# A change to a kernel

A Trainium2 kernel in raw Bass. Each change is traced through the code before it is run; then its result is given, and at the end why.

## The inputs

From the reference program:

~~~python
D_MODEL = 1024
BATCH = 1
SEQ = 256
DEPTH = 4
N_MIXERS = 3
FOX_HEADS = 16
FOX_HEAD_DIM = D_MODEL // FOX_HEADS
Q_BLOCK = 128
S5_GROUP = 16
S5_GROUPS = D_MODEL // S5_GROUP
S5_STATE = 64
SCAN_CHUNK = 128
POOL_WINDOWS = (2, 4, 8, 16)
POOL_GROUP = D_MODEL // len(POOL_WINDOWS)
D_FF = ((8 * D_MODEL + 3 * 256 - 1) // (3 * 256)) * 256
DN_ALPHA = (2.0 * DEPTH) ** 0.25
DN_BETA = (8.0 * DEPTH) ** -0.25
LN_EPS = 1e-5
N_FOX = (DEPTH + 2) // 3
N_S5 = (DEPTH + 1) // 3
N_POOL = DEPTH // 3
kernel_name = "fox_s5_pool_interleaved_deepnorm"
_drawn_inputs = setup_inputs
def setup_inputs(seed: int = 0) -> dict:
    key = jax.random.key(seed)
    ks = jax.random.split(key, 32)
    f32 = jnp.float32
    def nrm(k, shape, sc):
        return jax.random.normal(k, shape, f32) * sc
    d = D_MODEL
    a_im_base = math.pi * jnp.arange(S5_STATE, dtype=f32)
    return {
        "x": nrm(ks[0], (BATCH, SEQ, d), 1.0),
        "ln_g": 1.0 + nrm(ks[1], (DEPTH, 2, d), 0.02),
        "ln_b": nrm(ks[2], (DEPTH, 2, d), 0.02),
        "fox_w_qkv": nrm(ks[3], (N_FOX, d, 3 * d), d ** -0.5),
        "fox_w_f": nrm(ks[4], (N_FOX, d, FOX_HEADS), 0.1 * d ** -0.5),
        "fox_b_f": jax.random.uniform(ks[5], (N_FOX, FOX_HEADS), f32, 1.0, 6.0),
        "fox_w_o": nrm(ks[6], (N_FOX, d, d), DN_BETA * d ** -0.5),
        "s5_w_in": nrm(ks[7], (N_S5, d, d), d ** -0.5),
        "s5_a_re": -0.5 + nrm(ks[8], (N_S5, S5_GROUPS, S5_STATE), 0.01),
        "s5_a_im": a_im_base + nrm(ks[9], (N_S5, S5_GROUPS, S5_STATE), 0.01),
        "s5_log_dt": jax.random.uniform(ks[10], (N_S5, S5_GROUPS), f32, math.log(1e-3), math.log(1e-1)),
        "s5_b_re": nrm(ks[11], (N_S5, S5_GROUPS, S5_STATE, S5_GROUP), (2 * S5_GROUP) ** -0.5),
        "s5_b_im": nrm(ks[12], (N_S5, S5_GROUPS, S5_STATE, S5_GROUP), (2 * S5_GROUP) ** -0.5),
        "s5_c_re": nrm(ks[13], (N_S5, S5_GROUPS, S5_GROUP, S5_STATE), S5_STATE ** -0.5),
        "s5_c_im": nrm(ks[14], (N_S5, S5_GROUPS, S5_GROUP, S5_STATE), S5_STATE ** -0.5),
        "s5_d": nrm(ks[15], (N_S5, d), 1.0),
        "s5_w_glu": nrm(ks[16], (N_S5, d, 2 * d), DN_BETA * d ** -0.5),
        "s5_b_glu": nrm(ks[17], (N_S5, 2 * d), 0.02),
        "pool_w_in": nrm(ks[18], (N_POOL, d, d), d ** -0.5),
        "pool_w_grp": nrm(ks[19], (N_POOL, len(POOL_WINDOWS), POOL_GROUP, POOL_GROUP), POOL_GROUP ** -0.5),
        "pool_scale": 1.0 + nrm(ks[20], (N_POOL, d), 0.02),
        "pool_w_out": nrm(ks[21], (N_POOL, d, d), DN_BETA * d ** -0.5),
        "ffn_w1": nrm(ks[22], (DEPTH, d, D_FF), d ** -0.5),
        "ffn_w3": nrm(ks[23], (DEPTH, d, D_FF), d ** -0.5),
        "ffn_w2": nrm(ks[24], (DEPTH, D_FF, d), DN_BETA * D_FF ** -0.5),
    }
def setup_inputs(seed=0):
    import zlib
    import numpy as np
    out = dict(_drawn_inputs(seed))
    spreads = {}
    factors = {'fox_w_f': 37.087,
     's5_a_re': 64.0,
     's5_a_im': 64.0,
     's5_log_dt': 64.0,
     's5_b_re': 64.0,
     's5_b_im': 64.0,
     's5_c_re': 64.0,
     's5_c_im': 64.0,
     's5_b_glu': 28.294,
     'pool_scale': 76.324}
    for name, (base, spread) in spreads.items():
        noise = np.random.default_rng([zlib.crc32(name.encode()), seed]).standard_normal(out[name].shape)
        drawn = base * np.exp(spread * noise) if base else spread * noise
        out[name] = __import__('jax').numpy.asarray(drawn.astype(out[name].dtype))
    for name, factor in factors.items():
        out[name] = (out[name] * factor).astype(out[name].dtype)
    return out
~~~

## The kernel

This version passes the check below. Parts that the changes do not touch are left out, as marked.

~~~python
from contextlib import ExitStack
import numpy as np
import concourse.bass as bass
from concourse import mybir
F32 = mybir.dt.float32
F32R = mybir.dt.float32r
I32 = mybir.dt.int32
ALU = mybir.AluOpType
ACT = mybir.ActivationFunctionType
AX_X = mybir.AxisListType.X
P = 128
SEQ = 256
D = 1024
KC = D // P
TM = SEQ // P
HALF = 512
DEPTH = 4
D_FF = 2816
FCH = D_FF // P
HEADS, HD = 16, 64
PAIRS = HEADS // 2
# ... lines 22 to 25 left out
ALPHA = (2.0 * DEPTH) ** 0.25
# ... lines 27 to 30 left out
T_FOX = KC + 2 * PAIRS + KC
T_S5 = KC + 2 * KC
T_POOL = KC + 2 + KC
T_FFN = 3 * FCH
MIXERS = ("fox", "s5", "pool", "fox")
MIX_TILES = {"fox": T_FOX, "s5": T_S5, "pool": T_POOL}
C_ID = 0
# ... lines 38 to 41 left out
C_NSGN = C_SGN + 1
C_EPS = C_NSGN + 1
C_ID16 = C_EPS + 1
C_INV = C_ID16 + GC
C_N = C_INV + 4 * 16
# ... lines 47 to 65 left out
def build(nc, t, layers=DEPTH, last_ffn=True):
# ... lines 67 to 72 left out
    n_ln = 2 * layers
    with ExitStack() as ctx:
        def sb(name, shape, dt=F32):
            return ctx.enter_context(nc.sbuf_tensor(name, shape, dt))
        def sem(name):
            return ctx.enter_context(nc.semaphore(name))
        bank = [ctx.enter_context(nc.psum_tensor(f"bank{i}", [P, HALF], F32)) for i in range(8)]
        cst = sb("cst", [P, C_N])
# ... lines 81 to 83 left out
        x_tm = sb("x_tm", [P, TM, D])
        with ExitStack() as inner:
            xhi = inner.enter_context(nc.sbuf_tensor("xhi", [P, KC, SEQ], F32R))
            xlo = inner.enter_context(nc.sbuf_tensor("xlo", [P, KC, SEQ], F32R))
        toepA = sb("toepA", [P, GROUPS // 2, P])
        silu = sb("silu", [P, SEQ])
        hval = sb("hval", [P, SEQ])
        with ExitStack() as inner:
            hhi = inner.enter_context(nc.sbuf_tensor("hhi", [P, 2, SEQ], F32R))
# ... lines 93 to 100 stand in the diff
        with ExitStack() as inner:
            inner.enter_context(nc.sbuf_tensor("below_h3", [P, D + HALF], F32))
            h3hi = inner.enter_context(nc.sbuf_tensor("h3hi", [P, SEQ], F32R))
            h3lo = inner.enter_context(nc.sbuf_tensor("h3lo", [P, SEQ], F32R))
        slot = [sb(f"slot{i}", [P, 2 * D]) for i in range(5)]
        def h_buf(c):
            return (hhi[:, c % 2, :], hlo[:, c % 2, :]) if c < FCH - 1 else (h3hi[:, :], h3lo[:, :])
        smx = sb("smx", [P, 2, 8])
        wf = sb("wf", [P, 2, KC, HEADS])
# ... lines 110 to 116 left out
        def overlay(*specs):
            with ExitStack() as inner:
                return [inner.enter_context(nc.sbuf_tensor(n, s, d)) for n, s, d in specs]
# ... lines 120 to 123 left out
        qa, ka, vt, sc, pT, zg, ones = overlay(
            ("qa", [KQ, HEADS, SEQ], F32), ("ka", [KQ, HEADS, SEQ], F32), ("vt", [P, TM, D], F32),
            ("sc", [P, 2, 3 * P], F32), ("pT", [P, 2, 3 * P], F32), ("zg", [HEADS, 4, SEQ], F32), ("ones", [HEADS, SEQ], F32))
        BT = sb("BT", [P, GROUPS, P])
        CT = sb("CT", [P, GROUPS, STEP, GC])
        ones_row = prm[0:1, 0:2, :].rearrange("p a g -> p (a g)")
        bglu = BT[0:1, 48:64, :].rearrange("p g n -> p (g n)")
        dec = BT[:, 0:16, :].rearrange("p g n -> p (g n)")
        def toep_of(g):
            return toepA[:, g, :] if g < GROUPS // 2 else BT[:, g - GROUPS // 4, :]
        res = slot[0][:, :].rearrange("p (m d) -> p m d", m=TM)
        xval = slot[4][:, :].rearrange("p (b c) -> p b c", b=4)
        gb = slot[2][:, :].rearrange("p (k d) -> p k d", k=2)
        raw_landed = [sem(f"raw_landed{i}") for i in range(RAW)]
        w_hi, w_lo, w_used = sem("w_hi"), sem("w_lo"), sem("w_used")
        small_landed = sem("small_landed")
# ... lines 140 to 145 stand in the diff
        xnT_ready, xhi_ready, xT_ready = sem("xnT_ready"), sem("xhi_ready"), sem("xT_ready")
        gb_landed, x_ready = sem("gb_landed"), sem("x_ready")
        silu_ready = sem("silu_ready")
        h_ready, hhi_ready, hlo_ready = sem("h_ready"), sem("hhi_ready"), sem("hlo_ready")
        dve_own, act_own, pool_own = sem("dve_own"), sem("act_own"), sem("pool_own")
        stored = sem("stored")
        gate_ps, gate_z, gate_l, ka_rows, qa_rows = sem("gate_ps"), sem("gate_z"), sem("gate_l"), sem("ka_rows"), sem("qa_rows")
        v_sb, q_sb, k_sb = sem("v_sb"), sem("q_sb"), sem("k_sb")
        s_ps, s_sb, e_sb, p_sb = sem("s_ps"), sem("s_sb"), sem("e_sb"), sem("p_sb")
        pT_ps, pT_sb, o_ps, ohi_sb, olo_sb = sem("pT_ps"), sem("pT_sb"), sem("o_ps"), sem("ohi_sb"), sem("olo_sb")
        prm_act, prm_dve = sem("prm_act"), sem("prm_dve")
        lam_ready, zz_ready, bc_scaled, b0_copied, turns = sem("lam_ready"), sem("zz_ready"), sem("bc_scaled"), sem("b0_copied"), sem("turns")
        wb_ps, bt_sb, bt_made, m_ps, m_sb, m_d, m_st, zero_st, tables = (
            sem(n) for n in ("wb_ps", "bt_sb", "bt_made", "m_ps", "m_sb", "m_d", "m_st", "zero_st", "tables"))
        u_ps, ug0_sb, ug1_sb = sem("u_ps"), sem("ug0_sb"), sem("ug1_sb")
        tp_ld = [sem(f"tp_ld{j}") for j in range(4)]
        u0_sb, u1_sb, uT_ps, uT_sb = sem("u0_sb"), sem("u1_sb"), sem("uT_ps"), sem("uT_sb")
        u2_ld = [sem("u2_ld0"), sem("u2_ld1")]
        st_ps, st_sb, sw_ps, rot_sb, g_sb, gw_ps, hs_sb = (sem(n) for n in ("st_ps", "st_sb", "sw_ps", "rot_sb", "g_sb", "gw_ps", "hs_sb"))
        y_ps, y_sb, yT_ps, yhi_sb, ylo_sb = (sem(n) for n in ("y_ps", "y_sb", "yT_ps", "yhi_sb", "ylo_sb"))
        glu_ps, sig_sb = sem("glu_ps"), sem("sig_sb")
        pads_zero = sem("pads_zero")
        pu_sb, pm_sb, phi_sb, plo_sb = sem("pu_sb"), sem("pm_sb"), sem("phi_sb"), sem("plo_sb")
        pg_ps, zhi_sb, zlo_sb = sem("pg_ps"), sem("zhi_sb"), sem("zlo_sb")
        ident = cst[:, C_ID:C_ID + P]
# ... lines 171 to 199 left out
        def _(sp):
            sp.dma_start(x_tm[:, :, :], t["x"].rearrange("(m p) d -> p m d", m=TM)).then_inc(x_landed, 16)
            for dst, src in FIRST:
                sp.dma_start(dst, src).then_inc(small_landed, 16)
            for c in range(RAW):
                sp.dma_start(raw[:, c, :], t["w"][c]).then_inc(raw_landed[c], 16)
            for dst, src in LATER:
                sp.dma_start(dst, src).then_inc(later_landed, 16)
            def toep_load(j):
                dst = toepA[:, 16 * j:16 * j + 16, :] if j < 2 else BT[:, 16 * (j - 1):16 * (j - 1) + 16, :]
                sp.dma_start(dst, t["toep"][:, j * 2 * D:(j + 1) * 2 * D].rearrange("p (g n) -> p g n", g=16)).then_inc(tp_ld[j], 16)
# ... lines 211 to 214 left out
            def toep_moves(T0):
                sp.wait_ge(m_st, 16 * 64)
                sp.wait_ge(w_used, T0 + KC)
# ... lines 218 to 235 left out
            for c in range(RAW, n_tiles):
                sp.wait_ge(w_lo, c - RAW + 1)
                if T1 <= c < T1 + KC:
                    h, k = (c - T1) // 4, T1 + 2 * ((c - T1) % 4)
                    sp.dma_start(raw[:, c % RAW, :].rearrange("p (k d) -> p k d", k=2),
                                 t["w"][k:k + 2, :, h * HALF:(h + 1) * HALF].rearrange("k p d -> p k d")).then_inc(raw_landed[c % RAW], 16)
# ... lines 242 to 249 left out
        def _(pool):
# ... lines 251 to 258 left out
            def step(ins):
                own[0] += 1
                ins.then_inc(pool_own, 1)
                pool.wait_ge(pool_own, own[0])
# ... lines 263 to 271 left out
            def s5_parameters():
# ... lines 273 to 305 left out
                nc.gpsimd.memset(r(31)[:, 0:1], 0.0).then_inc(lam_ready, 1)
            def s5_turns():
                pool.wait_ge(xT_ready, 8)
# ... lines 309 to 326 left out
            for l in range(layers):
                kind = MIXERS[l]
                if kind == "fox":
                    if l > 0:
                        pool.wait_ge(x_ready, TM * 2 * l)
# ... lines 332 to 337 left out
                for k in range(2):
                    if kind == "s5" and k == 0:
                        pool.wait_ge(y_ps, 4)
                    if n > 0:
                        pool.wait_ge(x_ready, TM * n)
                    for q in range(2):
                        pool.dma_start(gb[:, q, :], t["ln_row"][q, n].partition_broadcast(P)).then_inc(gb_landed, 16)
# ... lines 345 to 357 left out
        def _(act):
            nxt = [0]
            own = [0]
            def step(ins):
                own[0] += 1
                ins.then_inc(act_own, 1)
                act.wait_ge(act_own, own[0])
            def hi(c):
                act.wait_ge(raw_landed[c % RAW], 16 * (c // RAW + 1))
                if c >= SPL:
                    act.wait_ge(w_used, c - SPL + 1)
                nc.scalar.activation(whi[:, c % SPL, :], raw[:, c % RAW, :], ACT.Copy).then_inc(w_hi, 1)
            def hi_to(c):
                while nxt[0] <= min(c, n_tiles - 1):
                    hi(nxt[0])
                    nxt[0] += 1
# ... lines 374 to 403 stand in the diff
                def chunk(c):
                    t0 = T0 + 3 * c
                    hi(t0 + 2)
                    act.wait_ge(w_used, t0 + (0 if c else 1))
# ... lines 408 to 410 left out
                    nc.scalar.activation(h_buf(c)[0], hval[:, :], ACT.Copy).then_inc(hhi_ready, 1)
# ... lines 412 to 414 left out
                def bt_block(b):
                    for i in range(2):
                        act.wait_ge(wb_ps, 2 * b + i + 1)
                        nc.scalar.copy(BT[:, 8 * b + 4 * i:8 * b + 4 * i + 4, :], bank[6 + i][:, :].rearrange("p (g n) -> p g n", g=4)).then_inc(bt_sb, 1)
                def m_half(h):
                    for i in range(2):
                        act.wait_ge(m_ps, 2 * h + i + 1)
                        nc.scalar.copy(Msb[h][:, 4 * i:4 * i + 4, :], bank[6 + i][:, :].rearrange("p (g n) -> p g n", g=4)).then_inc(m_sb, 1)
                s5_here = l == 0 and layers > 1
                for c in range(FCH - 1):
                    chunk(c)
                    if s5_here and c == 1:
                        act.wait_ge(bc_scaled, 1)
                        nc.scalar.copy(BTs[:, :, STEP - 1, :], BA).then_inc(b0_copied, 1)
# ... lines 429 to 433 left out
                act.wait_ge(w_used, T0 + 3 * c - 1)
                nc.scalar.activation(silu[:, :], bank[4][:, 0:SEQ], ACT.Silu).then_inc(silu_ready, 1)
                act.wait_ge(h_ready, E0 + c + 1)
                nc.scalar.activation(h_buf(c)[0], hval[:, :], ACT.Copy).then_inc(hhi_ready, 1)
                hi(T0 + T_FFN - 1)
# ... lines 439 to 444 stand in the diff
                act.wait_ge(gate_z, f + 1)
                step(nc.scalar.activation(zg[:, 2, :], zg[:, 1, :], ACT.Exp, scale=-1.0))
                nc.scalar.activation(zg[:, 2, :], zg[:, 2, :], ACT.Ln, bias=1.0).then_inc(gate_l, 1)
                for c in range(KC):
                    hi_to(T0 + c + 2)
                if l == 0 and layers > 1:
                    act.wait_ge(prm_dve, 1)
                    nc.scalar.activation(slot[0][:, 6 * GROUPS:8 * GROUPS], slot[0][:, 4 * GROUPS:6 * GROUPS], ACT.Sin).then_inc(prm_act, 1)
                for j in range(2):
                    act.wait_ge(w_used, T0 + KC)
                    nc.scalar.copy(vt[:, 0, j * HALF:(j + 1) * HALF], bank[j][:, :]).then_inc(v_sb, 1)
                E1 = PAIRS * f
                E2 = HEADS * f
                for j in range(PAIRS + 2):
# ... lines 459 to 461 left out
                    if j < PAIRS:
                        act.wait_ge(w_used, tq + 1)
                        for s in range(2):
                            nc.scalar.copy(qa[0:HD, 2 * j + s, :], bank[4][s * HD:(s + 1) * HD, 0:SEQ]).then_inc(q_sb, 1)
                        hi_to(tq + 3)
                    if j >= 2:
                        for s in range(2):
# ... lines 469 to 471 left out
                            nc.scalar.copy(pT[:, s, :], bank[s][:, 0:3 * P]).then_inc(pT_sb, 1)
                    if 1 <= j <= PAIRS:
                        for s in range(2):
                            act.wait_ge(s_sb, E2 + 2 * (j - 1) + s + 1)
                            nc.scalar.activation(sc[:, s, 0:P], sc[:, s, 0:P], ACT.Exp, scale=0.125,
                                                 bias=smx[:, s, 2:3], accum_out=smx[:, s, 4:5])
                            nc.scalar.activation(sc[:, s, P:3 * P], sc[:, s, P:3 * P], ACT.Exp, scale=0.125,
                                                 bias=smx[:, s, 3:4], accum_out=smx[:, s, 5:6]).then_inc(e_sb, 1)
# ... lines 480 to 486 stand in the diff
                def u_out(h):
                    act.wait_ge(u_ps, h + 1)
                    nc.scalar.copy(u_tm[:, 0, h * HALF:(h + 1) * HALF], bank[2 * h][:, :]).then_inc(u0_sb, 1)
# ... lines 490 to 492 left out
                def u_grouped(h):
                    act.wait_ge(u2_ld[h], 16 * 4)
                    q = slice(64 * h, 64 * h + 64)
                    nc.scalar.copy(Ugs[q, 0:8, :, :], U2s[q, 0:8, :, :]).then_inc(ug0_sb, 1)
                def u_turned(j):
                    act.wait_ge(uT_ps, j + 1)
                    nc.scalar.copy(Ust[:, 16 * j:16 * j + 16, :], bank[4 + j][:, :].rearrange("p (g n) -> p g n", g=16)).then_inc(uT_sb, 1)
                def states(j):
                    act.wait_ge(st_ps, j + 1)
                    nc.scalar.copy(Ssb[:, 16 * j:16 * j + 16, :], bank[j][:, :].rearrange("p (g n) -> p g n", g=16)).then_inc(st_sb, 1)
# ... lines 503 to 511 left out
                act.wait_ge(x_ready, TM * 2 * l)
# ... lines 513 to 540 left out
                for j in range(2):
                    for c in range(KC):
                        hi_to(min(T0 + KC + j * KC + c + 2, T0 + T_S5))
                    for m in range(TM):
                        if m == 0:
                            act.wait_ge(glu_ps, j + 1)
                        else:
                            act.wait_ge(w_used, T0 + KC + (j + 1) * KC)
                        nc.scalar.activation(slot[1][:, (2 * j + m) * HALF:(2 * j + m + 1) * HALF], bank[4 - 4 * j + 2 * m + 1][:, :], ACT.Sigmoid).then_inc(sig_sb, 1)
            def poolmix(l):
# ... lines 551 to 553 left out
                for c in range(KC):
                    hi_to(T0 + c + 2)
                    act.wait_ge(w_used, T0 + c + 1)
                    if c >= 2:
                        act.wait_ge(pm_sb, c - 1)
                    nc.scalar.copy(ub[c % 2][:, PADT:], bank[c % 2][:, 0:SEQ]).then_inc(pu_sb, 1)
                    if c >= 1:
                        act.wait_ge(pm_sb, c)
                        nc.scalar.copy(ohi[:, c - 1, :], slot[3][:, ((c - 1) % 2) * SEQ:((c - 1) % 2 + 1) * SEQ]).then_inc(phi_sb, 1)
                act.wait_ge(pm_sb, KC)
                nc.scalar.copy(ohi[:, KC - 1, :], slot[3][:, ((KC - 1) % 2) * SEQ:((KC - 1) % 2 + 1) * SEQ]).then_inc(phi_sb, 1)
                for c in range(2):
                    hi_to(T0 + KC + c + 2)
                    for e in range(4):
                        q = 4 * c + e
                        if e < 3:
                            act.wait_ge(pg_ps, 3 * c + e + 1)
# ... lines 571 to 577 stand in the diff
            n = 0
            f = 0
            for l in range(layers):
                kind = MIXERS[l]
# ... lines 582 to 584 left out
                elif kind == "s5":
# ... lines 586 to 593 left out
            for m in range(TM):
                act.wait_ge(x_ready, TM * (n_ln - 1) + m + 1)
                act.dma_start(t["out"][m * P:(m + 1) * P, :], x_tm[:, m, :]).then_inc(stored, 16)
            act.wait_ge(stored, 16 * TM)
        @block.vector
        def _(dve):
# ... lines 600 to 602 left out
            def step(ins):
                own[0] += 1
                ins.then_inc(dve_own, 1)
                dve.wait_ge(dve_own, own[0])
            def mark(ins):
                own[0] += 1
                ins.then_inc(dve_own, 1)
            def marked():
                dve.wait_ge(dve_own, own[0])
            def lo(c):
                dve.wait_ge(w_hi, c + 1)
                V.tensor_tensor(wlo[:, c % SPL, :], raw[:, c % RAW, :], whi[:, c % SPL, :].bitcast(F32), ALU.subtract).then_inc(w_lo, 1)
            def lo_to(c):
                while nxt[0] <= min(c, n_tiles - 1):
                    lo(nxt[0])
                    nxt[0] += 1
            def residual(n, m, j, src):
# ... lines 620 to 632 stand in the diff
                    V.tensor_tensor(x_tm[:, m, :], x_tm[:, m, :], gb[:, 1, :], ALU.add).then_inc(x_ready, 1)
            def mean_rstd(n, m):
# ... lines 635 to 691 stand in the diff
                n = 2 * l
                tables_here = l == 0 and layers > 1
                piece = [0]
                def table_piece():
# ... lines 696 to 698 left out
                def gate(c):
                    dve.wait_ge(silu_ready, E0 + c + 1)
                    dve.wait_ge(w_used, T0 + 3 * c + (2 if c == 0 else 0 if c == FCH - 1 else 1))
                    V.tensor_tensor(hval[:, :], bank[5][:, 0:SEQ], silu[:, :], ALU.mult).then_inc(h_ready, 1)
                def gate_lo(c):
                    dve.wait_ge(hhi_ready, E0 + c + 1)
                    V.tensor_tensor(h_buf(c)[1], hval[:, :], h_buf(c)[0].bitcast(F32), ALU.subtract).then_inc(hlo_ready, 1)
# ... lines 706 to 721 left out
                lo_to(T0 + 1)
                for c in range(FCH - 1):
                    chunk(c)
                gate(FCH - 1)
                gate_lo(FCH - 1)
                lo(T0 + T_FFN - 1)
# ... lines 728 to 733 stand in the diff
                lo_to(T0 + 2)
                dve.wait_ge(gate_ps, f + 1)
                step(V.tensor_scalar(zg[:, 0, :], bank[3][0:HEADS, 0:SEQ], bf[:, f:f + 1], None, ALU.add))
                step(V.tensor_scalar(zg[:, 3, :], zg[:, 0, :], -1.0, None, ALU.mult))
# ... lines 738 to 741 left out
                step(V.scalar_tensor_tensor(zg[:, 1, :], zg[:, 2, :], 8.0, zg[:, 3, :], ALU.mult, ALU.add))
# ... lines 743 to 750 left out
                dve.wait_ge(w_used, T0 + KC)
                for j in range(2):
                    V.tensor_copy(vt[:, 1, j * HALF:(j + 1) * HALF], bank[2 + j][:, :]).then_inc(v_sb, 1)
                for j in range(PAIRS + 2):
# ... lines 755 to 763 left out
                    if j < PAIRS:
                        dve.wait_ge(w_used, tq + 2)
# ... lines 766 to 768 left out
                    if 1 <= j <= PAIRS:
                        for s in range(2):
# ... lines 771 to 773 left out
                            V.tensor_tensor_reduce(sc[:, s, 0:P], bank[6 + s][:, 0:P], cst[:, C_MASK + P:C_MASK + 2 * P], 1.0, NEG,
                                                   ALU.add, ALU.max, smx[:, s, 0:1])
                            step(V.tensor_tensor_reduce(sc[:, s, P:3 * P], bank[6 + s][:, P:3 * P], cst[:, C_MASK:C_MASK + 2 * P], 1.0, NEG,
                                                        ALU.add, ALU.max, smx[:, s, 1:2]))
                            V.tensor_scalar(smx[:, s, 2:4], smx[:, s, 0:2], -0.125, None, ALU.mult).then_inc(s_sb, 1)
                    if j >= 2:
# ... lines 780 to 786 stand in the diff
                step(V.tensor_scalar(a, x, 1.4426950408889634, MAGIC, ALU.mult, ALU.add))
                step(V.tensor_scalar(a, a, MAGIC, None, ALU.subtract))
                step(V.tensor_scalar(a, a, -127.0, 128.0, ALU.max, ALU.min))
                step(V.scalar_tensor_tensor(b, a, -LN2_HI, x, ALU.mult, ALU.add))
                step(V.scalar_tensor_tensor(b, a, -LN2_LO, b, ALU.mult, ALU.add))
                step(V.tensor_scalar(ci.bitcast(I32), a, 127.0, float(1 << 23), ALU.add, ALU.mult))
# ... lines 793 to 831 left out
            def s5_scale(part):
# ... lines 833 to 846 left out
                if part == 3:
                    marked()
                    TT(BA, BA, wA, ALU.add).then_inc(bc_scaled, 1)
# ... lines 850 to 906 left out
            def s5(l, n):
# ... lines 908 to 916 left out
                def turned(j):
# ... lines 918 to 924 left out
                    V.tensor_tensor_scan(slot[3][:, c], dec[:, c], rotq, 0.0, ALU.mult, ALU.add).then_inc(g_sb, 1)
                    dve.wait_ge(g_sb, j + 1)
                def turned_back(j):
# ... lines 928 to 933 left out
                    V.tensor_tensor(Hs[:, q, 1:NBLK], rot3[:, :, 0:NBLK - 1], tmp3[:, :, 0:NBLK - 1], ALU.add).then_inc(hs_sb, 1)
                    dve.wait_ge(hs_sb, j + 1)
                def y_lo(b):
                    dve.wait_ge(yhi_sb, b + 1)
                    V.tensor_tensor(olo[:, b, :].rearrange("p (n s) -> p n s", s=STEP),
                                    ytbank[b][:, 0:SEQ].rearrange("p (s n) -> p n s", s=STEP),
                                    ohi[:, b, :].rearrange("p (n s) -> p n s", s=STEP).bitcast(F32), ALU.subtract).then_inc(ylo_sb, 1)
# ... lines 941 to 943 left out
                dve.wait_ge(x_ready, TM * 2 * l)
# ... lines 945 to 969 left out
                def glu(m, j):
                    dve.wait_ge(sig_sb, 2 * j + m + 1)
                    q = slice((2 * j + m) * HALF, (2 * j + m + 1) * HALF)
                    step(V.tensor_tensor(slot[3][:, q], bank[4 - 4 * j + 2 * m][:, :], slot[1][:, q], ALU.mult))
                    return slot[3][:, q]
# ... lines 975 to 981 left out
            def poolmix(l):
# ... lines 983 to 985 left out
                for c in range(KC):
# ... lines 987 to 1006 left out
                    V.tensor_tensor(pm[:, 0:r], pm[:, 0:r], u[:, PADT:PADT + r], ALU.subtract).then_inc(pm_sb, 1)
                    if c >= 1:
                        dve.wait_ge(phi_sb, c)
                        V.tensor_tensor(olo[:, c - 1, :], slot[3][:, ((c - 1) % 2) * SEQ:((c - 1) % 2 + 1) * SEQ], ohi[:, c - 1, :].bitcast(F32), ALU.subtract).then_inc(plo_sb, 1)
                c = KC
                dve.wait_ge(phi_sb, c)
                V.tensor_tensor(olo[:, c - 1, :], slot[3][:, ((c - 1) % 2) * SEQ:((c - 1) % 2 + 1) * SEQ], ohi[:, c - 1, :].bitcast(F32), ALU.subtract).then_inc(plo_sb, 1)
                for c in range(2):
                    lo_to(T0 + KC + c + 2)
                    for e in range(4):
# ... lines 1017 to 1023 stand in the diff
            n = 0
            f = 0
            for l in range(layers):
                kind = MIXERS[l]
                glu = None
# ... lines 1029 to 1031 left out
                elif kind == "s5":
                    glu = s5(l, n)
# ... lines 1034 to 1041 left out
        def _(pe):
            mm = nc.tensor.matmul
            def x_split(n, kc):
                if n is not None and kc % 2 == 0:
                    pe.wait_ge(xT_ready, 4 * n + kc // 2 + 1)
# ... lines 1047 to 1057 left out
            def tm(c, a_hi, a_lo, banks, first, last, done=None):
                s = c % SPL
                for m in range(TM):
                    cols = slice(m * P, (m + 1) * P)
# ... lines 1062 to 1070 left out
            def tm_end(acts, ready):
                def product(i, b, lo_act, lo_w, stop=False):
                    c, a_hi, a_lo = acts[i]
                    cols, half = slice(b // 2 * P, (b // 2 + 1) * P), slice(b % 2 * HALF, (b % 2 + 1) * HALF)
                    return mm(bank[b][:, :], (a_lo if lo_act else a_hi)[:, cols], (wlo if lo_w else whi)[:, c % SPL, half], start=False, stop=stop)
                def all3(i, b):
                    product(i, b, False, False)
                    product(i, b, False, True)
                    return product(i, b, True, False, i == 2)
                ready(0)
                all3(0, 0)
                ready(1)
                all3(1, 0)
                all3(0, 1)
                all3(1, 1)
                ready(2)
                for b in range(2):
                    product(2, b, False, False)
# ... lines 1089 to 1111 stand in the diff
                acc = bank[0:4]
                def up(c):
                    t0 = T0 + (0 if c == 0 else 3 * c - 2 if c == FCH - 1 else 3 * c - 1)
                    pe.wait_ge(w_lo, t0 + 1)
                    if E0 + c >= 1:
                        pe.wait_ge(silu_ready, E0 + c)
                    ins = fm(t0, bank[4][:, 0:SEQ], xhi, xlo, n=None if c else n)
                    used(ins)
# ... lines 1120 to 1164 left out
                t, h = T0 + T_FFN - 3, FCH - 3
# ... lines 1166 to 1169 left out
            def fox(l, f, n):
                T0 = starts[l]
                E1, E2 = PAIRS * f, HEADS * f
                for kc in range(KC):
                    b = kc // 2
                    if kc % 2 == 0:
                        pe.wait_ge(xval_ready[b % 2], 2 * n + b // 2 + 1)
                    ins = mm(bank[3][0:HEADS, 0:SEQ], wf[:, f, kc, :], xval[:, kc // 2, (kc % 2) * SEQ:(kc % 2 + 1) * SEQ], start=(kc == 0), stop=(kc == KC - 1))
                ins.then_inc(gate_ps, 1)
                for c in range(KC):
                    pe.wait_ge(w_lo, T0 + c + 1)
                    x_split(n, c)
                    def logits_read(m, ins):
                        if m == 0:
                            pe.wait_ge(gate_z, f + 1)
                    used(tm(T0 + c, xhi[:, c, :], xlo[:, c, :], bank[0:4], c == 0, c == KC - 1, logits_read if c == 0 else None))
                for j in range(PAIRS + 2):
# ... lines 1187 to 1220 left out
                    if j >= 2:
# ... lines 1222 to 1224 left out
                        for s in range(2):
                            h = 2 * (j - 2) + s
                            pe.wait_ge(pT_sb, E2 + h + 1)
                            dst = slice(s * HD, (s + 1) * HD)
# ... lines 1229 to 1232 left out
                pe.wait_ge(olo_sb, E1 + PAIRS)
# ... lines 1234 to 1238 left out
            def s5(l, n):
                T0 = starts[l]
                def u_tile(i):
# ... lines 1242 to 1244 left out
                    for m, k in ks:
# ... lines 1246 to 1248 left out
                        cols, half, dst = slice(m * P, (m + 1) * P), slice(k * HALF, (k + 1) * HALF), bank[2 * h + m][:, :]
# ... lines 1250 to 1271 left out
                def swapped(j):
                    pe.wait_ge(st_sb, j + 1)
                    mm(bank[j][:, :], perm, slot[3][:, j * HALF:(j + 1) * HALF], start=True, stop=True).then_inc(sw_ps, 1)
                def swapped_back(j):
                    pe.wait_ge(g_sb, j + 1)
                    mm(bank[j][:, :], perm, slot[3][:, j * HALF:(j + 1) * HALF], start=True, stop=True).then_inc(gw_ps, 1)
# ... lines 1278 to 1304 left out
                def bias(j, first):
                    for b in range(4):
                        v = b % 2
                        mm(bank[4 - 4 * j + b][:, :], ones_row, bglu[:, v * D + j * HALF:v * D + (j + 1) * HALF], start=first, stop=False)
                def glu(j, c):
                    pe.wait_ge(w_lo, T1 + j * KC + c + 1)
                    def done(m, ins):
                        if m == 0:
                            ins.then_inc(glu_ps, 1)
                    used(tm(T1 + j * KC + c, ohi[:, c, :], olo[:, c, :], bank[4 - 4 * j:8 - 4 * j], j == 0 and c == 0, c == KC - 1,
                            done if c == KC - 1 else None))
                for i in range(7):
                    u_tile(i)
                pe.wait_ge(ug0_sb, 1)
                pe.wait_ge(ug1_sb, 1)
                u_turned(0)
                u_turned(1)
# ... lines 1322 to 1351 left out
                bias(0, False)
                pe.wait_ge(ylo_sb, KC)
                for c in range(4, KC):
                    glu(0, c)
                bias(1, True)
                for c in range(KC):
                    glu(1, c)
            def poolmix(l, n):
                T0 = starts[l]
                for c in range(KC):
                    pe.wait_ge(w_lo, T0 + c + 1)
                    if c >= 2:
                        pe.wait_ge(pu_sb, c - 1)
                    ins = fm(T0 + c, bank[c % 2][:, 0:SEQ], xhi, xlo, n=n if c == 0 else None)
                    used(ins)
# ... lines 1367 to 1490 left out
~~~

## The check

Each version is built for the chip and then run in the instruction-level simulator with its race detector on. The run must end, and the outputs must be finite and agree with the reference within bounds. A version can fail by a data race, a semaphore race, a deadlock, NaN or inf, wrong values, a read of memory that it has not written, or a refusal by the build. The simulator fills memory that was never written with NaN and refuses most reads of bytes that still belong to an earlier tile.

## Change 1, to the kernel above

~~~diff
--- before.py
+++ after.py
@@ -93,8 +93,11 @@
             hlo = inner.enter_context(nc.sbuf_tensor("hlo", [P, 2, SEQ], F32R))
         turn_sb = sb("turn_sb", [P, 2, HALF])
         ln_col = sb("ln_col", [P, 2, 2 * DEPTH, KC])
-        stats = sb("stats", [P, TM, 2, 6])
-        mv = sb("mv", [P, TM, 2])
+        stats = sb("stats", [P, 2, 6])
+        mv = sb("mv", [P, 2])
+        sums = sb("sums", [P, 2])
+        nmean = sb("nmean", [P, 1])
+        ssq = sb("ssq", [P, 1])
         std = sb("std", [P, TM, 1])
         rstd = sb("rstd", [P, TM, 1])
         nmr = sb("nmr", [P, 1])
@@ -140,6 +143,7 @@
         later_landed, x_landed, bglu_landed = sem("later_landed"), sem("x_landed"), sem("bglu_landed")
         ones_set = sem("ones_set")
         sub_done = sem("sub_done")
+        mean_ready = sem("mean_ready")
         var_ready, std_ready, rstd_ready = sem("var_ready"), sem("std_ready"), sem("rstd_ready")
         xn_ready = [sem("xn0_ready"), sem("xn1_ready")]
         xval_ready = [sem("xval_dve"), sem("xval_act")]
@@ -374,30 +378,46 @@
             def ln(n, first, ahead):
                 if n >= 0:
                     nc.scalar.preload_act_table(ACT.Sqrt)
-                    for m in range(TM):
-                        act.wait_ge(var_ready, TM * n + m + 1)
-                        nc.scalar.activation(std[:, m, :], mv[:, m, 1:2], ACT.Sqrt, bias=cst[:, C_EPS:C_EPS + 1]).then_inc(std_ready, 1)
-                        if m == 0 and n < n_ln - 1:
-                            act.wait_ge(rstd_ready, n + 1)
-                            nc.scalar.activation(res[:, 0, :], res[:, 0, :], ACT.Identity, scale=rstd[:, 0, :], bias=nmr[:, :]).then_inc(xn_ready[0], 1)
-                            hi_to(first)
+                    act.wait_ge(mean_ready, n + 1)
+                    step(nc.scalar.activation(slot[4][:, 0:D], res[:, 0, :], ACT.Square, bias=nmean[:, :], accum_out=ssq[:, :]))
+                    nc.scalar.activation(std[:, 0, :], ssq[:, :], ACT.Sqrt, scale=1.0 / D, bias=cst[:, C_EPS:C_EPS + 1]).then_inc(std_ready, 1)
+                    if n < n_ln - 1:
+                        act.wait_ge(rstd_ready, n + 1)
+                        nc.scalar.activation(res[:, 0, :], res[:, 0, :], ACT.Identity, scale=rstd[:, 0, :], bias=nmr[:, :]).then_inc(xn_ready[0], 1)
+                        hi_to(first + 1)
+                    act.wait_ge(var_ready, n + 1)
+                    nc.scalar.activation(std[:, 1, :], mv[:, 1:2], ACT.Sqrt, bias=cst[:, C_EPS:C_EPS + 1]).then_inc(std_ready, 1)
                     if n == n_ln - 1:
                         return
-                hi_to(ahead)
-                for b in range(4):
-                    if b % 2:
-                        act.wait_ge(xnT_ready, 4 * (n + 1) + b + 1)
-                        for q in range(2):
-                            cols = slice(q * SEQ, (q + 1) * SEQ)
-                            k = 2 * b + q
-                            if n < 0:
-                                ins = nc.scalar.copy(xval[:, b, cols], bank[4 + b][:, cols])
-                            else:
-                                ins = nc.scalar.activation(xval[:, b, cols], bank[4 + b][:, cols], ACT.Identity,
-                                                           scale=ln_col[:, 0, n, k:k + 1], bias=ln_col[:, 1, n, k:k + 1])
-                        ins.then_inc(xval_ready[1], 1)
+                else:
+                    hi_to(ahead)
+                def out(dst, b, m):
+                    act.wait_ge(xnT_ready, 8 * (n + 1) + 4 * m + b + 1)
+                    for q in range(2):
+                        cols = slice(q * SEQ + m * P, q * SEQ + (m + 1) * P)
+                        k = 2 * b + q
+                        if n < 0:
+                            ins = nc.scalar.copy(dst(q, m), bank[4 + b][:, cols])
+                        else:
+                            ins = nc.scalar.activation(dst(q, m), bank[4 + b][:, cols], ACT.Identity,
+                                                       scale=ln_col[:, 0, n, k:k + 1], bias=ln_col[:, 1, n, k:k + 1])
+                    return ins
+                def value(b, m):
+                    return out(lambda q, m: xval[:, b, q * SEQ + m * P:q * SEQ + (m + 1) * P], b, m)
+                def high0(m):
+                    return out(lambda q, m: xhi[:, q, m * P:(m + 1) * P], 0, m)
+                def high(b):
                     act.wait_ge(xval_ready[b % 2], 2 * (n + 1) + b // 2 + 1)
                     nc.scalar.activation(xhi[:, 2 * b:2 * b + 2, :], xval[:, b, :].rearrange("p (k t) -> p k t", k=2), ACT.Copy).then_inc(xhi_ready, 1)
+                high0(0)
+                value(1, 0)
+                value(3, 0)
+                high0(1).then_inc(xhi_ready, 1)
+                value(1, 1).then_inc(xval_ready[1], 1)
+                high(1)
+                high(2)
+                value(3, 1).then_inc(xval_ready[1], 1)
+                high(3)
             def ffn(l):
                 T0 = starts[l] + MIX_TILES[MIXERS[l]]
                 E0 = FCH * l
@@ -439,6 +459,7 @@
                 if s5_here:
                     m_half(1)
                 nxt[0] = T0 + T_FFN
+                hi_to(T0 + T_FFN)
             def fox(l, f):
                 T0 = starts[l]
                 hi_to(T0 + 2)
@@ -480,7 +501,7 @@
                     if j >= 2:
                         act.wait_ge(o_ps, E1 + j - 1)
                         nc.scalar.copy(ohi[:, j - 2, :], bank[2 + j % 2][:, 0:SEQ]).then_inc(ohi_sb, 1)
-                for c in range(KC - 2):
+                for c in range(KC - 1):
                     hi_to(T0 + KC + 2 * PAIRS + c + 2)
             def s5(l):
                 T0 = starts[l]
@@ -571,7 +592,7 @@
                         else:
                             act.wait_ge(w_used, T0 + KC + c + 1)
                         nc.scalar.activation(xhi[:, q, :], bank[4 + q % 4][:, 0:SEQ], ACT.Copy, scale=pscale[:, q:q + 1]).then_inc(zhi_sb, 1)
-                for c in range(KC - 2):
+                for c in range(KC - 1):
                     hi_to(T0 + KC + 2 + c + 2)
             act.wait_ge(small_landed, 16 * len(FIRST))
             ln(-1, 0, 2)
@@ -620,13 +641,17 @@
                 if n > 0 and j == 0:
                     dve.wait_ge(x_ready, TM * (n - 1) + m + 1)
                 cols = slice(j * HALF, (j + 1) * HALF)
-                step(V.scalar_tensor_tensor(res[:, m, cols], x_tm[:, m, cols], ALPHA, src, ALU.mult, ALU.add))
-                return V.bn_stats(stats[:, m, j, :], res[:, m, cols])
+                if m == 0:
+                    mark(V.scalar_tensor_tensor(res[:, m, cols], x_tm[:, m, cols], ALPHA, src, ALU.mult, ALU.add, accum_out=sums[:, j:j + 1]))
+                else:
+                    step(V.scalar_tensor_tensor(res[:, m, cols], x_tm[:, m, cols], ALPHA, src, ALU.mult, ALU.add))
+            def measure(j):
+                mark(V.bn_stats(stats[:, j, :], res[:, 1, j * HALF:(j + 1) * HALF]))
             def x_affine(n, i):
                 m, part = i // 2, i % 2
                 if part == 0:
                     dve.wait_ge(gb_landed, 32 * (n + 1))
-                    dve.wait_ge(xn_ready[m], n + 1)
+                    dve.wait_ge(xn_ready[m], (m + 1) * (n + 1))
                     mark(V.tensor_tensor(x_tm[:, m, :], res[:, m, :], gb[:, 0, :], ALU.mult))
                 else:
                     marked()
@@ -635,57 +660,82 @@
                 dve.wait_ge(std_ready, TM * n + m + 1)
                 step(V.reciprocal(rstd[:, m, :], std[:, m, :]))
             def ln(n, first, ahead, last_tile=None, glu=None):
-                if n >= 0:
-                    if n == 0 and layers > 1:
-                        dve.wait_ge(lam_ready, 1)
-                    for m in range(TM):
-                        for j in range(2):
-                            if glu is None:
-                                b = 2 * m + j
-                                if b < 3:
-                                    dve.wait_ge(sub_done, 3 * (n - (1 if n > 2 else 0)) + b + 1)
-                                else:
-                                    dve.wait_ge(w_used, last_tile + 1)
-                                ins = residual(n, m, j, bank[b][:, :])
-                            elif j == 1:
-                                ins = residual(n, m, j, glu(m, j))
-                            if m == 1 and j == 0 and n < n_ln - 1:
-                                mean_rstd(n, 0)
-                                V.tensor_scalar(nmr[:, :], mv[:, 0, 0:1], rstd[:, 0, :], -1.0, ALU.mult, ALU.mult).then_inc(rstd_ready, 1)
-                        step(ins)
-                        V.bn_aggr(mv[:, m, :], stats[:, m, :, :]).then_inc(var_ready, 1)
-                    if n == n_ln - 1:
-                        dve.wait_ge(gb_landed, 32 * n_ln)
-                        for m in range(TM):
-                            dve.wait_ge(var_ready, TM * n + m + 1)
-                            step(V.scalar_tensor_tensor(x_tm[:, m, :], res[:, m, :], mv[:, m, 0:1], gb[:, 0, :], ALU.subtract, ALU.mult))
-                            mean_rstd(n, m)
-                            V.scalar_tensor_tensor(x_tm[:, m, :], x_tm[:, m, :], rstd[:, m, :], gb[:, 1, :], ALU.mult, ALU.add).then_inc(x_ready, 1)
+                def summed(m, j):
+                    if glu is not None:
+                        if j == 1:
+                            residual(n, m, j, glu(m, j))
                         return
-                    mean_rstd(n, 1)
-                    V.tensor_scalar(res[:, 1, :], res[:, 1, :], mv[:, 1, 0:1], rstd[:, 1, :], ALU.subtract, ALU.mult).then_inc(xn_ready[1], 1)
+                    b = 2 * m + j
+                    if b < 3:
+                        dve.wait_ge(sub_done, 3 * (n - (1 if n > 2 else 0)) + b + 1)
+                    else:
+                        dve.wait_ge(w_used, last_tile + 1)
+                    residual(n, m, j, bank[b][:, :])
+                def value(b, m):
+                    dve.wait_ge(xnT_ready, 8 * (n + 1) + 4 * m + b + 1)
+                    for q in range(2):
+                        cols = slice(q * SEQ + m * P, q * SEQ + (m + 1) * P)
+                        k = 2 * b + q
+                        if n < 0:
+                            ins = V.tensor_copy(xval[:, b, cols], bank[4 + b][:, cols])
+                        else:
+                            ins = V.tensor_scalar(xval[:, b, cols], bank[4 + b][:, cols], ln_col[:, 0, n, k:k + 1], ln_col[:, 1, n, k:k + 1], ALU.mult, ALU.add)
+                    if m == 1:
+                        ins.then_inc(xval_ready[0], 1)
                 def x_lo(b):
                     dve.wait_ge(xval_ready[b % 2], 2 * (n + 1) + b // 2 + 1)
                     dve.wait_ge(xhi_ready, 4 * (n + 1) + b + 1)
                     V.tensor_tensor(xlo[:, 2 * b:2 * b + 2, :], xval[:, b, :].rearrange("p (k t) -> p k t", k=2),
                                     xhi[:, 2 * b:2 * b + 2, :].bitcast(F32), ALU.subtract).then_inc(xT_ready, 1)
-                for b in (0, 2):
-                    dve.wait_ge(xnT_ready, 4 * (n + 1) + b + 1)
-                    if n < 0:
-                        V.tensor_copy(xval[:, b, :], bank[4 + b][:, :]).then_inc(xval_ready[0], 1)
-                    else:
-                        for q in range(2):
-                            cols = slice(q * SEQ, (q + 1) * SEQ)
-                            ins = V.tensor_scalar(xval[:, b, cols], bank[4 + b][:, cols], ln_col[:, 0, n, 2 * b + q:2 * b + q + 1],
-                                                  ln_col[:, 1, n, 2 * b + q:2 * b + q + 1], ALU.mult, ALU.add)
-                        ins.then_inc(xval_ready[0], 1)
-                    if b == 0:
-                        lo_to(first)
-                        x_lo(0)
+                if n >= 0:
+                    if n == 0 and layers > 1:
+                        dve.wait_ge(lam_ready, 1)
+                    summed(0, 0)
+                    summed(0, 1)
+                    marked()
+                    V.tensor_scalar(nmean[:, :], sums[:, 0:1], sums[:, 1:2], -1.0 / D, ALU.add, ALU.mult).then_inc(mean_ready, 1)
+                    summed(1, 0)
+                    if glu is None:
+                        measure(0)
+                    if n < n_ln - 1:
+                        mean_rstd(n, 0)
+                        dve.wait_ge(mean_ready, n + 1)
+                        V.tensor_scalar(nmr[:, :], nmean[:, :], rstd[:, 0, :], None, ALU.mult).then_inc(rstd_ready, 1)
+                    summed(1, 1)
+                    if glu is not None:
+                        measure(0)
+                    measure(1)
+                    marked()
+                    V.bn_aggr(mv[:, :], stats[:, :, :]).then_inc(var_ready, 1)
+                    if n == n_ln - 1:
+                        dve.wait_ge(gb_landed, 32 * n_ln)
+                        dve.wait_ge(mean_ready, n + 1)
+                        dve.wait_ge(var_ready, n + 1)
+                        step(V.scalar_tensor_tensor(x_tm[:, 0, :], res[:, 0, :], nmean[:, :], gb[:, 0, :], ALU.add, ALU.mult))
+                        mean_rstd(n, 0)
+                        V.scalar_tensor_tensor(x_tm[:, 0, :], x_tm[:, 0, :], rstd[:, 0, :], gb[:, 1, :], ALU.mult, ALU.add).then_inc(x_ready, 1)
+                        step(V.scalar_tensor_tensor(x_tm[:, 1, :], res[:, 1, :], mv[:, 0:1], gb[:, 0, :], ALU.subtract, ALU.mult))
+                        mean_rstd(n, 1)
+                        V.scalar_tensor_tensor(x_tm[:, 1, :], x_tm[:, 1, :], rstd[:, 1, :], gb[:, 1, :], ALU.mult, ALU.add).then_inc(x_ready, 1)
+                        return
+                    value(0, 0)
+                    dve.wait_ge(var_ready, n + 1)
+                    mean_rstd(n, 1)
+                    for j in range(2):
+                        cols = slice(j * HALF, (j + 1) * HALF)
+                        V.tensor_scalar(res[:, 1, cols], res[:, 1, cols], mv[:, 0:1], rstd[:, 1, :], ALU.subtract, ALU.mult).then_inc(xn_ready[1], 1)
+                else:
+                    value(0, 0)
+                value(0, 1)
+                if n < 0:
+                    lo_to(first)
+                x_lo(0)
+                value(2, 0)
                 x_lo(1)
-                lo_to(ahead)
-                for b in (2, 3):
-                    x_lo(b)
+                value(2, 1)
+                x_lo(2)
+                x_lo(3)
+                lo_to(ahead if n < 0 else first + 1)
             def ffn(l):
                 T0 = starts[l] + MIX_TILES[MIXERS[l]]
                 E0 = FCH * l
@@ -728,6 +778,7 @@
                 if tables_here:
                     s5_diagonal()
                 nxt[0] = T0 + T_FFN
+                lo_to(T0 + T_FFN)
             def fox(l, f):
                 T0 = starts[l]
                 E1, E2 = PAIRS * f, HEADS * f
@@ -780,7 +831,7 @@
                         dve.wait_ge(ohi_sb, E1 + j - 1)
                         V.tensor_tensor(olo[:, j - 2, :], bank[2 + j % 2][:, 0:SEQ], ohi[:, j - 2, :].bitcast(F32), ALU.subtract).then_inc(olo_sb, 1)
                 for c in range(KC - 1):
-                    lo_to(min(T0 + KC + 2 * PAIRS + c + 2, T0 + T_FOX - 1))
+                    lo_to(T0 + KC + 2 * PAIRS + c + 2)
                     if l == 0 and layers > 1:
                         s5_scale(c)
             def vexp(y, x, a, b, ci):
@@ -1017,7 +1068,7 @@
                         q = 4 * c + e
                         dve.wait_ge(zhi_sb, q + 1)
                         V.scalar_tensor_tensor(xlo[:, q, :], bank[4 + q % 4][:, 0:SEQ], pscale[:, q:q + 1], xhi[:, q, :].bitcast(F32), ALU.mult, ALU.subtract).then_inc(zlo_sb, 1)
-                for c in range(KC - 2):
+                for c in range(KC - 1):
                     lo_to(T0 + KC + 2 + c + 2)
             dve.wait_ge(small_landed, 16 * len(FIRST))
             ln(-1, 0, 2)
@@ -1089,23 +1140,25 @@
                     product(2, b, True, False)
                 for b in range(2):
                     product(2, b, False, True, True).then_inc(sub_done, 1)
-                for i in range(3):
-                    ins = all3(i, 2)
-                ins.then_inc(sub_done, 1)
-                for i in range(3):
-                    used(all3(i, 3))
+                all3(0, 2)
+                used(all3(0, 3))
+                all3(1, 2)
+                all3(2, 2).then_inc(sub_done, 1)
+                used(all3(1, 3))
+                used(all3(2, 3))
             def used(ins):
                 ins.then_inc(w_used, 1)
             def lnT(n, src):
                 for m in range(TM):
-                    if n >= 0:
-                        pe.wait_ge(xn_ready[m], n + 1)
                     for b in range(4):
+                        if n >= 0 and m == 0 and b == 0:
+                            pe.wait_ge(xn_ready[0], n + 1)
+                        if n >= 0 and m == 1 and b % 2 == 0:
+                            pe.wait_ge(xn_ready[1], 2 * n + b // 2 + 1)
                         for q in range(2):
                             ins = nc.tensor.transpose(bank[4 + b][:, q * SEQ + m * P:q * SEQ + (m + 1) * P],
                                                       src[:, m, (2 * b + q) * P:(2 * b + q + 1) * P], ident)
-                        if m == TM - 1:
-                            ins.then_inc(xnT_ready, 1)
+                        ins.then_inc(xnT_ready, 1)
             def ffn(l, n):
                 T0 = starts[l] + MIX_TILES[MIXERS[l]]
                 E0 = FCH * l
~~~

### Trace

1. Hunks in order.
- Allocation: `stats` and `mv` lose their `m` axis; `sums`, `nmean` and `ssq` are new.
- Semaphore: `mean_ready` is new.
- ACT `ln`: row 0 variance by `ACT.Square` into `slot[4][:, 0:D]`; `high0` fills `xhi` chunks 0 and 1 from bank 4; value copies are split by `m`.
- ACT `ffn`, `fox`, `poolmix`: one more tile converted ahead.
- DVE `residual`, `measure`, `x_affine`, `ln`: row 0 by sums, row 1 by `bn_stats`; `xn_ready[1]` now rises twice per norm.
- DVE `ffn`, `fox`, `poolmix`: matching `lo_to`.
- PE `tm_end`: banks 2 and 3 interleaved. `lnT`: `xnT_ready` rises 8 times per norm.

2. `xnT_ready` counts. For n=-1 the values are 1..4 for m=0 and 5..8 for m=1. Readers wait `8 * (n + 1) + 4 * m + b + 1`: b=3, m=1 gives 8. For n=3, b=0, m=0 the wait is 33, after 32 increments. The last norm does no transposes and returns on both readers, so n=6 ends at 64 and agrees.

3. `xn_ready[1]` counts. PE waits `2 * n + b // 2 + 1` at b=0 and b=2: 1 and 2 for n=0, 13 and 14 for n=6. The first half covers columns 0..511, which b=0,1 read; the second covers b=2,3. `x_affine` waits `(m + 1) * (n + 1)`: 2(n+1) for row 1, the full norm. Row 0 still rises once.

4. Can `high`, `x_lo` and `value` form a cycle? Take n=0.
- ACT: `high0(1)` puts `xhi_ready` at 5, `value(1, 1)` puts `xval_ready[1]` at 3, `high(1)` puts `xhi_ready` at 6, and `high(2)` waits `xval_ready[0]` at 4.
- DVE: `value(0, 1)` makes it 3, `x_lo(0)` needs `xhi_ready` 5, `x_lo(1)` needs 6, `value(2, 1)` makes it 4.
- Then `high(2)` gives 7, `value(3, 1)` gives `xval_ready[1]` 4, `high(3)` gives 8.

The chain advances, and PE needs only `xn_ready`.

5. Row 0 arithmetic. `sums` holds two half sums; `(s0 + s1) * -1/D` is minus the mean. `Square` with that bias, accumulated, gives D times the variance, and `scale=1.0 / D` plus epsilon restores it. `nmr = nmean * rstd` is the right Identity bias. `marked()` precedes the read of `sums`, `step` precedes the read of `ssq`, and DVE waits `mean_ready` before reusing `nmean`. The final norm uses `ALU.add` with `nmean`, correct in sign. Whether `accum_out` on `scalar_tensor_tensor` sums is not stated by the Trainium skill; with `ALU.add` as last operation a sum is the plausible meaning.

6. Reuse of the small tiles. `mv` is overwritten by `bn_aggr` in norm n+1; ACT's read in norm n was awaited by `mean_rstd(n, 1)`. `nmean` is read by `Square`, completed before `std_ready`, which DVE awaited. `nmr` is read by the row 0 Identity, which `x_affine` awaits through `xn_ready[0]`. `stats` has only DVE users.

7. Does `Square` into `slot[4][:, 0:D]` trample live `xval`? It covers b=0,1. The previous norm's `x_lo` reads precede `mean_ready` on DVE, and the gate matmul precedes `gate_ps`, which DVE awaited. Later, `value(0, 0)` waits on `xnT_ready`, behind PE's wait on `xn_ready[0]`, behind the ACT `step`. Table-building users of slot 4 are in omitted lines and are not judged.

8. `high0` writes `xhi` earlier than before. PE readers of the old `xhi` precede the transposes in PE order, and matmuls complete in order; DVE readers precede `mean_ready`. The output is F32R on an ACT write like the old one. `xlo` subtracts the stored `xhi`, so a last-bit difference between ACT and DVE affine results is absorbed.

9. `tm_end`. Tile 0 serves banks 0, 1 and 2 before `used(all3(0, 3))`, so its increment covers all its reads. Tile 1's follows `all3(1, 3)`, tile 2's ends the list. `sub_done` for bank 2 comes after `all3(2, 2)`. Bank 3 is still guarded by `last_tile + 1`.

10. Prefetch. `hi(c)` waits `c - SPL + 1`. The constant `SPL` is omitted. Were it 3, tile T would need T-2 uses, supplied by `used(all3(0, 3))`, and `hi_to(first + 1)` would need one more, supplied by tile 1; a larger one needs fewer. Neither depends on the DVE work blocked behind them. Fox: `T0 + 8 + 16 + 6 + 2 = T0 + T_FOX`; pool: `T0 + 8 + 2 + 6 + 2 = T0 + T_POOL`. Both are the next tile, with DVE matching ACT. The end of the list is bounded by `n_tiles - 1`.

11. GLU path. `residual` now returns None; its j=0 call lies in omitted lines 975 to 981, so use of that return cannot be judged. `measure(0)` runs after `summed(1, 1)`, so res row 1, half 0 is already written.

12. PSUM banks 4 to 7. Before, `xnT_ready` rose only after m=1, and bank 4 had one reader. Now `high0(0)` on ACT and `value(0, 0)` on DVE await the same count and both read bank 4. At n=-1 PE goes on to write bank 4 columns P..2P-1 with nothing waiting for the m=0 readers. At n>=0 PE's m=1 writes follow DVE's `value(0, 0)` through `xn_ready[1]`, but not ACT's `high0(0)`, `value(1, 0)` or `value(3, 0)`. The bytes are disjoint for write against read, and the other pair is two reads. The Trainium skill's PSUM page says any two engines on one bank and quadrant at once collide, reads included. By bytes there is no conflict; by bank there is one, depending on timing.

13. Weighing. Counts, cycles, arithmetic and byte lifetimes hold. The one exposed place is step 12, a hazard by the chip's bank rule. Whether the check reports it with disjoint bytes is uncertain. The riskiest new access, `Square` into slot 4, is closed by `act.wait_ge(mean_ready, n + 1)`. The forecast leans to a pass, with a bank conflict as the leading alternative.

Verdict before the run: it passes the check (chance of passing: 62 in 100).

### Result

The version failed with a data race.

~~~text
PsumBankConflict: PSUM bank conflict (core 0): DVE READ(bank4) and the earlier PE WRITE(bank4) both use PSUM bank 4, partitions 0-31, and nothing orders them: the earlier instruction is PE instruction #10 and engine DVE is only synchronized with PE instructions through #2.
Prior Instruction I-6020 :  PE Matmult out=[dt.float32@bank4_set+384:[[512, 128], [1, 128]]] in=[dt.float32@cst_set:[[611, 128], [1, 128]], dt.float32@x_tm_set+1152:[[2048, 128], [1, 128]]] start_tensor_calc=True stop_tensor_calc=True is_transpose=True tile_size=(128, 128) tile_position=(0, 0)  update:S[xnT_ready]++1
Current Instruction I-3328 : DVE TensorCopy wait:S[xnT_ready]>=1 out=[dt.float32@slot4_set:[[2048, 128], [1, 128]]] in=[dt.float32@bank4_set:[[512, 128], [1, 128]]] 
~~~

## Trying a fix

Step 12 found this fault. PE #10 is the transpose into bank 4 at offset 384, q=1, m=1, that raises `xnT_ready`. The DVE TensorCopy is `value(0, 0)` at n=-1, synchronized only through PE #2. Step 12's ACT pair also needs ordering.

~~~diff
--- before.py
+++ after.py
@@ -145,4 +145,5 @@
         sub_done = sem("sub_done")
         mean_ready = sem("mean_ready")
+        row0_read = [sem("row0_dve"), sem("row0_act")]
         var_ready, std_ready, rstd_ready = sem("var_ready"), sem("std_ready"), sem("rstd_ready")
         xn_ready = [sem("xn0_ready"), sem("xn1_ready")]
@@ -410,7 +411,7 @@
                     act.wait_ge(xval_ready[b % 2], 2 * (n + 1) + b // 2 + 1)
                     nc.scalar.activation(xhi[:, 2 * b:2 * b + 2, :], xval[:, b, :].rearrange("p (k t) -> p k t", k=2), ACT.Copy).then_inc(xhi_ready, 1)
-                high0(0)
-                value(1, 0)
-                value(3, 0)
+                high0(0).then_inc(row0_read[1], 1)
+                value(1, 0).then_inc(row0_read[1], 1)
+                value(3, 0).then_inc(row0_read[1], 1)
                 high0(1).then_inc(xhi_ready, 1)
                 value(1, 1).then_inc(xval_ready[1], 1)
@@ -674,4 +675,9 @@
                 def value(b, m):
                     dve.wait_ge(xnT_ready, 8 * (n + 1) + 4 * m + b + 1)
+                    if b == 0:
+                        if m == 0:
+                            dve.wait_ge(row0_read[1], 3 * (n + 1) + 1)
+                        else:
+                            dve.wait_ge(xhi_ready, 4 * (n + 1) + 1)
                     for q in range(2):
                         cols = slice(q * SEQ + m * P, q * SEQ + (m + 1) * P)
@@ -681,6 +687,5 @@
                         else:
                             ins = V.tensor_scalar(xval[:, b, cols], bank[4 + b][:, cols], ln_col[:, 0, n, k:k + 1], ln_col[:, 1, n, k:k + 1], ALU.mult, ALU.add)
-                    if m == 1:
-                        ins.then_inc(xval_ready[0], 1)
+                    ins.then_inc(xval_ready[0] if m == 1 else row0_read[0], 1)
                 def x_lo(b):
                     dve.wait_ge(xval_ready[b % 2], 2 * (n + 1) + b // 2 + 1)
@@ -727,9 +732,9 @@
                 else:
                     value(0, 0)
+                value(2, 0)
                 value(0, 1)
                 if n < 0:
                     lo_to(first)
                 x_lo(0)
-                value(2, 0)
                 x_lo(1)
                 value(2, 1)
@@ -1156,4 +1161,9 @@
                         if n >= 0 and m == 1 and b % 2 == 0:
                             pe.wait_ge(xn_ready[1], 2 * n + b // 2 + 1)
+                        if m == 1:
+                            if b % 2 == 0:
+                                pe.wait_ge(row0_read[0], 2 * (n + 1) + b // 2 + 1)
+                            else:
+                                pe.wait_ge(row0_read[1], 3 * (n + 1) + b // 2 + 2)
                         for q in range(2):
                             ins = nc.tensor.transpose(bank[4 + b][:, q * SEQ + m * P:q * SEQ + (m + 1) * P],
~~~

PE now writes row 1 of each bank after that bank's row 0 readers, and on bank 4 DVE follows ACT for both rows. The counts are two DVE and three ACT increments per norm. No cycle appears: every row 0 read needs only row 0 transposes, which precede row 1 on PE. Risks are the two added semaphores, the likely `lnT(-1, ...)` call in left-out lines, and a later fault around slot 4 that the first hid. Chance of passing: 77 in 100.

The patched version passed the check.

The pass confirms that the added order removes the reported conflict and creates no deadlock; it was not run on a chip. The patch cures the fault. It gives up overlap between row 0 reads and row 1 writes of one bank, and between ACT and DVE on bank 4. "needs only row 0 transposes" is false: `value(0, 0)` also waits for `high0(0)`. That `lnT` is called with n=-1 rests on left-out lines; the transpose of `x_tm` in the message agrees with it. No hunk was tested alone.

## Why change 1 failed

The deciding rule is in the Trainium skill's PSUM page: accesses by two engines to one bank and quadrant need an order, whatever the bytes. Before the change, `if m == TM - 1:` held each bank's increment until its last transpose, and a single compute engine then read that bank.

A chip is exposed too: the page describes error 1004 and wrong data in colliding reads, if the accesses overlap (not run).

The trace in hindsight. Step 12 reached the place: "At n=-1 PE goes on to write bank 4 columns P..2P-1 with nothing waiting for the m=0 readers". It then set this against "The bytes are disjoint", though its next sentences cite a rule under which bytes do not matter, and step 13, uncertain whether the check would report it, leaned to a pass, which the run refuted. The missing order follows from counting transposes per increment and needs no timing argument.

Step 12's list for n>=0 also leaves out DVE's `value(2, 0)`, which stood after `value(0, 1)` and so after a wait for a row 1 transpose. Nothing made PE's row 1 write of bank 6 wait for it.

The pair `high0(0)` on ACT and `value(0, 0)` on DVE was set aside by bytes as "two reads", although the rule that step 12 cites next says "reads included". No run reported that pair; the patched version orders it, with DVE after ACT in both rows. The counts in steps 2 to 4 recount correctly.

To carry over. When a change signals a PSUM bank's readers before all writes to that bank are done, or splits its readers over two engines, check order per bank and quadrant for every pair of engines, reads against reads included; disjoint columns close nothing.
